# A change to a kernel

A Trainium2 kernel in raw Bass for eight cores. Each change is traced through the code before it is run; then its result is given, and at the end why.

## The inputs

From the reference program:

~~~python
D_MODEL = 1024
BATCH = 1
SEQ = 128
DEPTH = 2
DEC_BATCH = 1
DEC_SEQ = 512
PAST_LEN = 256
GRID_W = 64
HEAD_DIM = 64
RET_HEADS = 4
RWKV_HEADS = 8
MLSTM_HEADS = 4
RET_W = RET_HEADS * HEAD_DIM
RWKV_W = RWKV_HEADS * HEAD_DIM
MLSTM_W = MLSTM_HEADS * HEAD_DIM
MIX_W = RET_W + RWKV_W + MLSTM_W
RWKV_DECAY_RANK = 64
RWKV_A_RANK = 64
RWKV_GATE_RANK = 128
MLSTM_GATES = 2 * 2 * MLSTM_HEADS
RET_IN = 4 * RET_W
RWKV_IN = 3 * RWKV_W + RWKV_DECAY_RANK + RWKV_A_RANK + RWKV_GATE_RANK
MLSTM_IN = 4 * MLSTM_W + MLSTM_GATES
IN_COLS = RET_IN + RWKV_IN + MLSTM_IN
CHUNK = 128
ROPE_BASE = 10000.0
PEER_HEADS = 8
PEER_NKEYS = 128
PEER_EXPERTS = PEER_NKEYS * PEER_NKEYS
PEER_QDIM = 256
PEER_HALF = PEER_QDIM // 2
PEER_TOPK = 16
PEER_BLOCK = 128
DEEPNORM_ALPHA = (2 * DEPTH) ** 0.25
DEEPNORM_BETA = (8 * DEPTH) ** -0.25
LN_EPS = 1e-5
kernel_name = 'hybrid_ret_rwkv7_mlstm_peer_dit_step'
~~~

The reference program's inputs, by name, type and shape, before any split over the cores:

~~~text
x_prompt: float32 [1, 128, 1024]
x_sample: float32 [1, 512, 1024]
c: float32 [1, 1024]
state_ret: float32 [1, 2, 2, 4, 64, 64]
state_rwkv: float32 [1, 2, 2, 8, 64, 64]
state_mlstm_c: float32 [1, 2, 2, 4, 64, 64]
state_mlstm_n: float32 [1, 2, 2, 4, 64]
state_mlstm_m: float32 [1, 2, 2, 4]
c_ctx: float32 [1024]
w_mod: float32 [2, 1024, 6144]
b_mod: float32 [2, 6144]
w_in: float32 [2, 1024, 3856]
w_out: float32 [2, 1024, 1024]
ret_decay: float32 [2, 2, 4]
ret_gn: float32 [2, 2, 256]
rwkv_mu: float32 [2, 1792]
rwkv_w0: float32 [2, 2, 512]
rwkv_w_up: float32 [2, 2, 64, 512]
rwkv_a0: float32 [2, 2, 512]
rwkv_a_up: float32 [2, 2, 64, 512]
rwkv_g_up: float32 [2, 128, 512]
rwkv_kk: float32 [2, 512]
rwkv_ka: float32 [2, 512]
rwkv_rk: float32 [2, 512]
rwkv_gn: float32 [2, 2, 512]
mlstm_conv: float32 [2, 3, 512]
mlstm_gate_bias: float32 [2, 2, 2, 4]
mlstm_gn: float32 [2, 2, 256]
ln1: float32 [2, 2, 1024]
ln2: float32 [2, 2, 1024]
peer_wq: float32 [2, 1024, 2048]
peer_keys: float32 [2, 8, 2, 128, 128]
peer_u: float32 [2, 16384, 1024]
peer_v: float32 [2, 16384, 1024]
~~~

## The kernel

This version passes the check below. Parts that the changes do not touch are left out, as marked.

~~~python
from contextlib import ExitStack
import concourse.bass as bass
from concourse import mybir
P = 128
D_MODEL = 1024
KC = D_MODEL // P
NT = 4
TOK = NT * P
CORES = 8
LAT_CORES = 6
PRE_CORES = CORES - LAT_CORES
OWN_TILES = NT // 2
# ... lines 13 to 31 left out
NB = 64
DENSE = NT - 1
TD = DENSE * P
NBATCH = TD // NB
GRP = 4
NGRP = P // GRP
NPRM = 46
AHEAD = GRP - 1
# ... lines 40 to 58 left out
    def __init__(self, eng, sem, before=0):
        self.eng, self.sem, self.before, self.n = eng, sem, before, 0
# ... lines 61 to 100 left out
def build(nc, D):
    with ExitStack() as ctx:
# ... lines 103 to 115 left out
        row_loaded = [ctx.enter_context(nc.semaphore(f"row{b}_loaded")) for b in range(BUFS_DENSE + BUFS_OWN)]
# ... lines 117 to 182 left out
def normalise(nc, X, hT, modT, first, PS, ident, nt, hi=None, lo=None, columns=None):
    with Phase(nc, "x_loaded stats_ready var_ready root_ready inv_ready norm_ready turned cols_act cols_dve hi_ready lo_ready " + ("cond_loaded silu_ready b_loaded w0_loaded w1_loaded w2_loaded w3_loaded summed mod_kept cols_ready mod_ready" if columns else "")) as ph:
        S = ph.sem
# ... lines 186 to 194 left out
        def cols(t):
            return slice(t * P, (t + 1) * P)
# ... lines 197 to 201 left out
        with nc.Block() as block:
            @block.sync
            def _(sp):
                if columns:
                    sp.dma_start(cond[:], D["cond"]).then_inc(S("cond_loaded"), 16)
                    sp.dma_start(bcol[:], D["b_modT"][0][:, 0:2 * KC]).then_inc(S("b_loaded"), 16)
                    for n in range(KC):
                        if n >= 4:
                            sp.wait_ge(S("summed"), n - 3)
                        sp.dma_start(wm[:, n % 4, :], part_rows(D, 0, 0, n)).then_inc(S(f"w{n % 4}_loaded"), 16)
# ... lines 212 to 214 left out
            def _(dve):
                def add_mod(n):
                    dve.wait_ge(S(f"w{n % 4}_loaded"), 16 * (n // 4 + 1))
# ... lines 218 to 302 left out
def project_in(nc, D, layer, hh, hl, B, edge, modT, gcol, scond, PS, ident, ones):
# ... lines 304 to 324 left out
    with Phase(nc, "prm_loaded c_loaded zeroed p0_loaded p1_loaded m0_loaded m1_loaded m2_loaded hi_ready split acc_ready raw_ready raw2_ready mixed taken key_ready squared "
                   "sums_ready root_wanted root_ready norm_ready spread_ready spread_read silu_done low_done part_ready part_kept part_turned summed mod_kept "
                   "cols_ready mod_ready gate_in gate_abs gate_exp gate_log dve_step") as ph:
        S = ph.sem
# ... lines 329 to 346 left out
        with nc.Block() as block:
            @block.sync
            def _(sp):
                sp.dma_start(prm[:], D["prm"][layer]).then_inc(S("prm_loaded"), 16)
                for i in range(NP):
# ... lines 352 to 358 left out
                    sp.dma_start(piece(raw, i), given).then_inc(S(f"p{i % 2}_loaded"), 16)
# ... lines 360 to 363 left out
                    if 0 <= n < NM:
# ... lines 365 to 367 left out
                        sp.dma_start(wm[:, n % 3, :], D["w_mod"][layer][kc * P:(kc + 1) * P, part * MOD_W:(part + 1) * MOD_W]).then_inc(S(f"m{n % 3}_loaded"), 16)
# ... lines 369 to 434 left out
            def _(act):
                def high(i):
                    if i >= NP:
                        return
                    act.wait_ge(S(f"p{i % 2}_loaded"), 16 * (i // 2 + 1))
# ... lines 440 to 445 left out
                def after(c):
# ... lines 447 to 454 left out
                    elif c in LOWS:
                        rows, f = ((slice(0, 64), ACT.Tanh), (slice(0, P), ACT.Sigmoid))[c - LOWS[0]]
# ... lines 457 to 508 left out
            def _(dve):
# ... lines 510 to 521 left out
                def add_mod(n):
                    dve.wait_ge(S(f"m{n % 3}_loaded"), 16 * (n // 3 + 1))
# ... lines 524 to 594 left out
HEADS = [(h, h // 2, slice(64 * (h % 2), 64 * (h % 2) + 64), 2 * (h % 2) + h // 2) for h in range(4)]
# ... lines 596 to 636 left out
def rwkv_scan(nc, B, W, PS, ident, ones, keep, units, out_tiles):
# ... lines 638 to 643 left out
    with Phase(nc, "dve_step hist_kept " + " ".join(f"{n}{d}" for n in names.split() for d in range(2))) as ph:
        def S(name, d):
            return ph.sem(f"{name}{d}")
# ... lines 647 to 654 left out
        def where(u, d):
            way, t, half = units[u][d]
            return way, t, half, slice(tile_cols(t), tile_cols(t) + P), t < out_tiles
# ... lines 658 to 662 left out
        with nc.Block() as block:
            @block.tensor
            def _(pe):
                def z_round(u, d):
                    way, t, half, cols, _ = where(u, d)
                    free_side(pe, u, "z", d)
                    c = slice(half * HALF_C, (half + 1) * HALF_C)
# ... lines 670 to 707 left out
                def tail_round(u, d):
# ... lines 709 to 713 left out
                    for j in range(2):
                        c = slice(j * P, (j + 1) * P)
# ... lines 716 to 889 left out
            def _(pool):
                def snapshot(u, d):
                    way, _, half, _, _ = where(u, d)
                    js = slice(2 * half, 2 * half + 2)
# ... lines 894 to 909 left out
            def _(dve):
# ... lines 911 to 931 left out
                def start_state(u, d):
                    way, t, half, _, _ = where(u, d)
                    at = NT - 1 - t if way else t
                    for x in range(2):
                        q = slice(64 * x, 64 * x + 64)
# ... lines 937 to 959 left out
                def finish_unit(u, d):
                    way, t, half, _, out = where(u, d)
                    js = slice(2 * half, 2 * half + 2)
# ... lines 963 to 969 left out
                    for x in range(2):
                        q = slice(64 * x, 64 * x + 64)
# ... lines 972 to 1049 left out
def linear(nc, D, layer, B, keep, PS, ident, ones):
# ... lines 1051 to 1054 left out
    before = [max([v for v in range(u) if units[v][1] == units[u][1]], default=None) for u in range(U)]
    cut = [u for u in range(U) if units[u][0] == NT - 1 and units[u][1] == 1]
    H1 = HD + 1
    with Phase(nc, "loaded zeroed lg_ready dist_ready w_ready filled b_ready c_ready cb_ready cb_read g_ready gl_ready chain_done logs_ready sm_ready cs_ready exp_ready "
                   "turned qk_ready k_turned ku_ready kr_ready v_ready s_ready sc_ready sct_turned sct_ready start_ready start_out start_read out_ready out_read "
                   "state_ready num_ready y_done dve_step") as ph:
        S = ph.sem
# ... lines 1062 to 1082 left out
        def span(d):
            return slice(seen[d][0], seen[d][-1] + 1)
        def cols(t):
            return slice(1 + t * P, 1 + (t + 1) * P)
# ... lines 1087 to 1091 left out
        with nc.Block() as block:
# ... lines 1093 to 1098 left out
            def _(pool):
# ... lines 1100 to 1115 left out
                for d in range(2):
                    fill(pool.tensor_copy(ws[:, d, :, 0:4], bc(fret[:, d, 0, :], 1, NT)))
                    for x in range(2):
                        q = slice(HD * x, HD * x + HD)
# ... lines 1120 to 1132 left out
            def _(pe):
# ... lines 1134 to 1147 left out
                def operand(u, h, key):
                    j, q = h // 2, slice(HD * (h % 2), HD * (h % 2) + HD)
# ... lines 1150 to 1156 left out
                def read_start(u):
# ... lines 1158 to 1163 left out
                    for h in range(8):
                        j, q = h // 2, slice(HD * (h % 2), HD * (h % 2) + HD)
# ... lines 1166 to 1256 left out
            def _(dve):
# ... lines 1258 to 1315 left out
                for x in range(2):
                    q = slice(HD * x, HD * x + HD)
# ... lines 1318 to 1351 left out
def mix_out(nc, D, layer, B, src, dst, gcol, PS, ident, ones, sel=None, own_idx=None, own_loaded=None):
    chan, tokm, prm, Y = B["chan"], B["tokm"], B["prm"], B["Y"]
    SEMS = ("x0_loaded x1_loaded w_loaded wo_loaded rk_step rk_ready sil_ready og_ready gb_made gbs_ready heads_ready centred squared hvar_ready hroot_ready "
# ... lines 1355 to 1358 left out
    with Phase(nc, SEMS) as ph:
        S = ph.sem
# ... lines 1361 to 1368 left out
        with nc.Block() as block:
            @block.sync
            def _(sp):
# ... lines 1372 to 1376 left out
                for t in range(0 if own else min(2, nt)):
                    sp.dma_start(x[:, t, :], src[t]).then_inc(S(f"x{t}_loaded"), 16)
                for t in range(outs):
                    if not own and t + 2 < nt:
                        sp.wait_ge(S("var_ready"), t + 1)
                        sp.dma_start(x[:, t % 2, :], src[t + 2]).then_inc(S(f"x{t % 2}_loaded"), 16)
# ... lines 1383 to 1387 left out
            def _(pool):
# ... lines 1389 to 1391 left out
                for t in range(nt):
                    c = slice(tile_cols(t), tile_cols(t) + P)
# ... lines 1394 to 1427 left out
            def _(pe):
# ... lines 1429 to 1439 left out
                def turn(t):
# ... lines 1441 to 1443 left out
                    for k in range(KC):
                        turned, cols = PS[:, 6 + k // 4, (k % 4) * P:(k % 4 + 1) * P], slice(k * P, (k + 1) * P)
# ... lines 1446 to 1476 left out
            def _(dve):
# ... lines 1478 to 1502 left out
                def second(t):
# ... lines 1504 to 1509 left out
                    dve.wait_ge(own_loaded if own else S(f"x{t % 2}_loaded"), 16 * (t // 2) + 16)
# ... lines 1511 to 1529 left out
def route(nc, D, layer, hh, hl, PS, ident, nt, picks, slots=None, following=None):
    with ExitStack() as ctx:
        iota = tile(nc, ctx, "iota", [P, P])
        with ExitStack() as c2:
# ... lines 1534 to 1538 left out
            with Phase(nc, "e_ready exp_ready slots_ready slots_kept turned dve_step u0_loaded u1_loaded uhi_ready u_split h_ready gelu_ready "
# ... lines 1540 to 1552 left out
def queries_own(nc, D, layer, hT, scores, iota, PS):
    BUFS = 4
    with Phase(nc, "k_loaded acc_ready q_ready s_ready s_read " + " ".join(f"w{b}_loaded" for b in range(BUFS))) as ph:
        S = ph.sem
# ... lines 1557 to 1559 left out
        with nc.Block() as block:
            @block.sync
            def _(sp):
                for g in range(16):
                    if g >= BUFS:
                        sp.wait_ge(S("acc_ready"), g - BUFS + 1)
                    sp.dma_start(wt[:, g % BUFS], D["wq"][layer, g]).then_inc(S(f"w{g % BUFS}_loaded"), 16)
# ... lines 1567 to 1570 left out
            def _(pe):
                def queries_of(g):
                    pe.wait_ge(S(f"w{g % BUFS}_loaded"), 16 * (g // BUFS + 1))
# ... lines 1574 to 1604 left out
def queries(nc, D, layer, hh, hl, scores, iota, PS, nt, modT, scond, ones):
    with Phase(nc, "k_loaded wa_loaded wb_loaded hi_ready split acc_ready q_ready s_ready s_read b_loaded m0_loaded m1_loaded m2_loaded summed mod_kept cols_ready mod_ready") as ph:
        S = ph.sem
# ... lines 1608 to 1614 left out
        with nc.Block() as block:
            @block.sync
            def _(sp):
                sp.dma_start(keys[:], D["keys"][layer]).then_inc(S("k_loaded"), 16)
                sp.dma_start(iota[:], D["c_iota"]).then_inc(S("k_loaded"), 16)
                for i in range(0, 8):
                    for b in range(2):
# ... lines 1622 to 1626 left out
                        if n < KC:
                            if n >= 3:
                                sp.wait_ge(S("summed"), 2 * (n - 2))
                            sp.dma_start(wm[:, n % 3, :], part_rows(D, layer + 1, 0, n)).then_inc(S(f"m{n % 3}_loaded"), 16)
# ... lines 1631 to 1682 left out
            def _(dve):
# ... lines 1684 to 1692 left out
                def add_mod(n):
                    dve.wait_ge(S(f"m{n % 3}_loaded"), 16 * (n // 3 + 1))
# ... lines 1695 to 1719 left out
def top_pairs(nc, D, ph, K, scores, slots, picks, iota, PS, ident, nt, ahead):
    S = ph.sem
    NEG = -3.0e38
    with nc.Block() as block:
        def store_ahead(sp, h):
            sp.wait_ge(S("gelu_ready"), h + 1)
            sp.dma_start(D["ahead"][h], K["ge"][:, h % 4, :]).then_inc(S(f"ahead{h % 4}_stored"), 16)
        @block.sync
        def _(sp):
            if ahead:
                for h in range(NGRP):
                    if h >= 2:
                        sp.wait_ge(S("u_split"), h - 1)
                    sp.dma_start(K["u"][:, h % 2, :], D["ut"][h][:, AHEAD, :]).then_inc(S(f"u{h % 2}_loaded"), 16)
                    if h >= 3:
                        store_ahead(sp, h - 3)
                for h in range(NGRP - 3, NGRP):
                    store_ahead(sp, h)
                for b in range(4):
                    sp.wait_ge(S(f"ahead{b}_stored"), 16 * (NGRP // 4))
        @block.gpsimd
        def _(pool):
            for h in range(NGRP if ahead else 0):
                pool.wait_ge(S("uhi_ready"), h + 1)
                pool.tensor_tensor(K["ul"][:, h % 2].rearrange("p k n -> p (k n)"), K["u"][:, h % 2, :],
                                   K["uh"][:, h % 2].rearrange("p k n -> p (k n)").bitcast(F32), ALU.subtract).then_inc(S("u_split"), 1)
        @block.scalar
        def _(act):
# ... lines 1748 to 1750 left out
            def u_hi(h):
                act.wait_ge(S(f"u{h % 2}_loaded"), 16 * (h // 2 + 1))
                if h >= 2:
                    act.wait_ge(S("h_ready"), h - 1)
                act.activation(K["uh"][:, h % 2].rearrange("p k n -> p (k n)"), K["u"][:, h % 2, :], ACT.Copy).then_inc(S("uhi_ready"), 1)
            if ahead:
                u_hi(0)
                for h in range(NGRP):
                    if h + 1 < NGRP:
                        u_hi(h + 1)
                    act.wait_ge(S("h_ready"), h + 1)
                    if h >= 4:
                        act.wait_ge(S(f"ahead{h % 4}_stored"), 16 * (h // 4))
                    act.activation(K["ge"][:, h % 4, :], PS[:, 1 + h % 2, 0:TD], ACT.Gelu).then_inc(S("gelu_ready"), 1)
# ... lines 1765 to 1851 left out
        def _(pe):
            def turn(t):
                pe.wait_ge(S("slots_ready"), t + 1)
                if t:
                    pe.wait_ge(S("slots_kept"), t)
                for i in range(3):
                    mm = pe.transpose(PS[:, 0, i * P:(i + 1) * P], K["sl"][:, i, :], ident[:])
                mm.then_inc(S("turned"), 1)
            if ahead:
                hh, hl = ahead
                for h in range(NGRP):
                    pe.wait_ge(S("u_split"), h + 1)
                    if h >= 2:
                        pe.wait_ge(S("gelu_ready"), h - 1)
                    n = 0
                    for k in range(KC):
                        for wt, x in ((K["uh"], hh), (K["uh"], hl), (K["ul"], hh)):
                            mm = pe.matmul(PS[:, 1 + h % 2, 0:TD], wt[:, h % 2, k, :], x[:, k, 0:TD], start=(n == 0), stop=(n == 3 * KC - 1))
                            n += 1
                    mm.then_inc(S("h_ready"), 1)
                    if h in TURN_AFTER:
                        turn(TURN_AFTER.index(h))
                for t in range(len(TURN_AFTER), nt - 1):
                    turn(t)
    ph.meet()
def spread(nc, D, slots, iota, PS):
    OCT, SETS, BANKS = 8, 4, 7
    ROUNDS = TD // OCT
    QB = NB // 4
    with Phase(nc, "iota_placed first_ready second_ready gated w_ready w_read s0_stored s1_stored") as ph:
        S = ph.sem
        A, Bh = ph.sb("A", [P, SETS, OCT, P]), ph.sb("Bh", [P, SETS, OCT, P])
        Wt = ph.sb("Wt", [P, 2, P, NB])
        ramp = bc(PS[:, BANKS, 0:P], 1, OCT)
        def of_slots(i, r):
            return bc(slots[:, i, r * OCT:(r + 1) * OCT], 2, P)
        with nc.Block() as block:
            @block.vector
            def _(dve):
                dve.wait_ge(S("iota_placed"), 1)
                for r in range(ROUNDS):
                    if r >= SETS:
                        dve.wait_ge(S("w_ready"), 2 * (r - SETS + 1))
                    dve.tensor_tensor(A[:, r % SETS], of_slots(0, r), ramp, ALU.is_equal).then_inc(S("first_ready"), 1)
                    dve.tensor_tensor(Bh[:, r % SETS], of_slots(1, r), ramp, ALU.is_equal).then_inc(S("second_ready"), 1)
            @block.gpsimd
            def _(pool):
                for r in range(ROUNDS):
                    pool.wait_ge(S("first_ready"), r + 1)
                    pool.tensor_tensor(A[:, r % SETS], A[:, r % SETS], of_slots(2, r), ALU.mult).then_inc(S("gated"), 1)
            @block.tensor
            def _(pe):
                for q in range(2 * ROUNDS):
                    r = q // 2
                    pe.wait_ge(S("gated"), r + 1)
                    pe.wait_ge(S("second_ready"), r + 1)
                    if q >= BANKS:
                        pe.wait_ge(S("w_read"), q - BANKS + 1)
                    for i in range(4):
                        t = 4 * (q % 2) + i
                        mm = pe.matmul(PS[:, q % BANKS, i * P:(i + 1) * P], A[:, r % SETS, t, :], Bh[:, r % SETS, t, :], start=True, stop=True)
                    mm.then_inc(S("w_ready"), 1)
            @block.scalar
            def _(act):
                act.activation(PS[:, BANKS, 0:P], iota[:], ACT.Copy).then_inc(S("iota_placed"), 1)
                for q in range(2 * ROUNDS):
                    n, at = q // QB, 4 * (q % QB)
                    if at == 0 and n >= 2:
                        act.wait_ge(S(f"s{n % 2}_stored"), 16 * (n // 2))
                    act.wait_ge(S("w_ready"), q + 1)
                    act.activation(Wt[:, n % 2, :, at:at + 4], PS[:, q % BANKS, :].rearrange("p (t e) -> p e t", t=4), ACT.Copy).then_inc(S("w_read"), 1)
            @block.sync
            def _(sp):
                for n in range(NBATCH):
                    sp.wait_ge(S("w_read"), (n + 1) * QB)
                    sp.dma_start(D["wts"][n], Wt[:, n % 2]).then_inc(S(f"s{n % 2}_stored"), 16)
                for b in range(2):
                    sp.wait_ge(S(f"s{b}_stored"), 16 * (NBATCH // 2))
        ph.meet()
def experts(nc, D, layer, hh, hl, ffn, hrow, picks, row_loaded, PS):
    UB, LAST = 3, GRP - 1
    OT = 2 * DENSE
    HIDDEN = [t for t in range(P) if t % GRP != LAST]
    SEMS = ("u0_loaded u1_loaded u2_loaded v0_loaded v1_loaded g0_loaded g1_loaded a0_loaded a1_loaded uhi_ready u_split vhi_ready v_split h_ready gelu_ready "
            "wf_ready whi_ready w_split tile_done kept dve_step ")
    with Phase(nc, SEMS + GATHERED) as ph:
        S = ph.sem
        u = ph.sb("u", [P, UB, KC * P])
        uh, ul = ph.sb("uh", [P, 2, KC, P], F32R), ph.sb("ul", [P, 2, KC, P], F32R)
        v = ph.sb("v", [P, 2, GRP, D_MODEL])
        vh, vl = ph.sb("vh", [P, 2, D_MODEL], F32R), ph.sb("vl", [P, 2, D_MODEL], F32R)
        g, ga = ph.sb("g", [P, 2, NBATCH, GRP, NB]), ph.sb("ga", [P, 2, TD])
# ... lines 1944 to 1950 stand in the diff
            return HIDDEN.index(t)
        def flat(w):
            return w.rearrange("p k n -> p (k n)")
# ... lines 1954 to 1974 stand in the diff
                    h, n = hid(t), 0
                    pe.wait_ge(S("u_split"), h + 1)
                    if h >= 2:
                        pe.wait_ge(S("gelu_ready"), h - 1)
                    for k in range(KC):
                        for wt, x in ((uh, hh), (uh, hl), (ul, hh)):
                            mm = pe.matmul(PS[:, 6 + h % 2, 0:TD], wt[:, h % 2, k, :], x[:, k, 0:TD], start=(n == 0), stop=(n == 3 * KC - 1))
                            n += 1
                    mm.then_inc(S("h_ready"), 1)
                def outputs(t):
                    pe.wait_ge(S("w_split"), t + 1)
                    pe.wait_ge(S("v_split"), t + 1)
                    for o in range(DENSE):
                        toks, n = slice(o * P, (o + 1) * P), 0
                        for wt, x in ((wh, vh), (wh, vl), (wl, vh)):
                            for c in range(2):
                                mm = pe.matmul(PS[:, 2 * o + c, :], wt[:, t % 2, toks], x[:, t % 2, c * 512:(c + 1) * 512],
                                               start=(t == 0 and n == 0), stop=(t == P - 1 and n == 2))
                            n += 1
                    mm.then_inc(S("tile_done"), 1)
                hidden(0)
                for t in range(P):
                    if t + 1 in HIDDEN:
                        hidden(t + 1)
                    outputs(t)
            @block.scalar
            def _(act):
                def u_hi(t):
                    h = hid(t)
                    act.wait_ge(S(f"u{h % UB}_loaded"), 16 * (h // UB + 1))
                    if h >= 2:
                        act.wait_ge(S("h_ready"), h - 1)
# ... lines 2007 to 2013 stand in the diff
                def gelu(t):
                    h = hid(t)
                    act.wait_ge(S("h_ready"), h + 1)
                    if h >= 2:
                        act.wait_ge(S("wf_ready"), HIDDEN[h - 2] + 1)
                    act.activation(ge[:, h % 2, :], PS[:, 6 + h % 2, 0:TD], ACT.Gelu).then_inc(S("gelu_ready"), 1)
                def w_hi(t):
                    act.wait_ge(S("wf_ready"), t + 1)
                    if t >= 2:
                        act.wait_ge(S("tile_done"), t - 1)
                    act.activation(wh[:, t % 2, :], wf[:, t % 2, :], ACT.Copy).then_inc(S("whi_ready"), 1)
                u_hi(0)
                u_hi(1)
                v_hi(0)
# ... lines 2028 to 2034 stand in the diff
                    if t + 2 in HIDDEN:
                        u_hi(t + 2)
                    if t + 1 in HIDDEN:
                        gelu(t + 1)
                    if t + 1 < P:
                        w_hi(t + 1)
                act.wait_ge(S("tile_done"), P)
                for o in range(OT):
                    act.activation(ffn[:, o // 2, (o % 2) * 512:(o % 2 + 1) * 512], PS[:, o, :], ACT.Copy).then_inc(S("kept"), 1)
                act.wait_ge(S("kept"), OT)
            @block.gpsimd
            def _(pool):
# ... lines 2047 to 2052 stand in the diff
            def _(dve):
                def u_lo(t):
                    h = hid(t)
                    dve.wait_ge(S("uhi_ready"), h + 1)
                    if h >= 2:
                        dve.wait_ge(S("h_ready"), h - 1)
                    dve.tensor_tensor(flat(ul[:, h % 2]), u[:, h % UB, :], flat(uh[:, h % 2]).bitcast(F32), ALU.subtract).then_inc(S("u_split"), 1)
                def v_lo(t):
                    i = t // GRP
                    dve.wait_ge(S("vhi_ready"), t + 1)
                    if t >= 2:
                        dve.wait_ge(S("tile_done"), t - 1)
                    dve.tensor_tensor(vl[:, t % 2, :], v[:, i % 2, t % GRP, :], vh[:, t % 2, :].bitcast(F32), ALU.subtract).then_inc(S("v_split"), 1)
                def weigh(t):
                    i, e = t // GRP, t % GRP
                    if e == LAST:
                        dve.wait_ge(S(f"a{i % 2}_loaded"), 16 * (i // 2 + 1))
                        act = ga[:, i % 2, :]
                    else:
                        dve.wait_ge(S("gelu_ready"), hid(t) + 1)
                        act = ge[:, hid(t) % 2, :]
                    dve.wait_ge(S(f"g{i % 2}_loaded"), 16 * (i // 2 + 1))
                    if t >= 2:
                        dve.wait_ge(S("w_split"), t - 1)
                    dve.tensor_tensor(wf[:, t % 2, :].rearrange("p (n t) -> p n t", t=NB), act.rearrange("p (n t) -> p n t", t=NB),
                                      g[:, i % 2, :, e, :], ALU.mult).then_inc(S("wf_ready"), 1)
                def w_lo(t):
                    dve.wait_ge(S("whi_ready"), t + 1)
                    if t >= 2:
                        dve.wait_ge(S("tile_done"), t - 1)
                    dve.tensor_tensor(wl[:, t % 2, :], wf[:, t % 2, :], wh[:, t % 2, :].bitcast(F32), ALU.subtract).then_inc(S("w_split"), 1)
                expert_numbers(dve, S, Chain(dve, S("dve_step")), W)
                u_lo(0)
                u_lo(1)
                v_lo(0)
                weigh(0)
                w_lo(0)
                for t in range(P):
                    if t + 1 < P:
# ... lines 2092 to 2098 stand in the diff
                        w_lo(t + 1)
                join_sums(dve, S, W)
        ph.meet()
def token_rows(nc, hT, t, hrow, PS, ident):
    with Phase(nc, "turned kept") as ph:
        S = ph.sem
        with nc.Block() as block:
            @block.tensor
            def _(pe):
                for k in range(KC):
                    mm = pe.transpose(PS[:, k // 4, (k % 4) * P:(k % 4 + 1) * P], hT[:, k, t * P:(t + 1) * P], ident[:])
                mm.then_inc(S("turned"), 1)
            @block.scalar
            def _(act):
                act.wait_ge(S("turned"), 1)
                act.activation(hrow[:], PS[:, 0:2, :].rearrange("p b n -> p (b n)"), ACT.Copy).then_inc(S("kept"), 1)
                act.wait_ge(S("kept"), 1)
        ph.meet()
GATHERED = "index_ready dots dots_gelu weight_ready added acc_zero "
def gather_tiles(ph, hrow, picks, out, row_loaded):
    bufs = len(row_loaded)
    W = {n: ph.sb("x_" + n, [P, P]) for n in ("number", "dot", "weight")}
    W |= {"index": ph.sb("x_index", [P, P], U32), "ring": ph.sb("x_ring", [P, bufs, D_MODEL]), "sum": ph.sb("x_sum", [P, D_MODEL])}
    W |= {"hrow": hrow, "picks": picks, "out": out, "bufs": bufs, "row_loaded": row_loaded}
    return W
def fetch_row(pool, S, D, W, n):
    b, free = n % W["bufs"], n - W["bufs"] + 1
    if free > 0:
        pool.wait_ge(S("dots"), min(free, P))
    if free > P:
        pool.wait_ge(S("added"), free - P)
    where = bass.IndirectOffsetOnAxis(W["index"][:, n % P:n % P + 1], 0)
    pool.indirect_dma_start(W["ring"][:, b, :], None, D["pu" if n < P else "pv"], where).then_inc(W["row_loaded"][b], 16)
def expert_numbers(dve, S, ch, W):
    ch(dve.memset(W["dot"][:], 0.0))
    ch(dve.scalar_tensor_tensor(W["number"][:], W["picks"][:, 0, :], float(P), W["picks"][:, 1, :], ALU.mult, ALU.add))
    dve.tensor_copy(W["index"][:], W["number"][:]).then_inc(S("index_ready"), 1)
def dot_gelu(act, S, W):
    act.wait_ge(S("dots"), P)
    act.activation(W["dot"][:], W["dot"][:], ACT.Gelu).then_inc(S("dots_gelu"), 1)
def use_row(dve, S, W, n):
    b = n % W["bufs"]
    row = W["ring"][:, b, :]
    if n == P:
        dve.wait_ge(S("dots_gelu"), 1)
        dve.tensor_tensor(W["weight"][:], W["dot"][:], W["picks"][:, 2, :], ALU.mult).then_inc(S("weight_ready"), 1)
        dve.wait_ge(S("weight_ready"), 1)
        dve.wait_ge(S("acc_zero"), 2)
    dve.wait_ge(W["row_loaded"][b], 16 * (n // W["bufs"] + 1))
    if n < P:
        dve.tensor_tensor_reduce(row, row, W["hrow"][:], 1.0, 0.0, ALU.mult, ALU.add, W["dot"][:, n:n + 1]).then_inc(S("dots"), 1)
    else:
        s = n - P
        acc = (W["out"], W["sum"][:])[s % 2]
        if s >= 2:
            dve.wait_ge(S("added"), s - 1)
        dve.scalar_tensor_tensor(acc, row, W["weight"][:, s:s + 1], acc, ALU.mult, ALU.add).then_inc(S("added"), 1)
def join_sums(dve, S, W):
    dve.wait_ge(S("added"), P)
    dve.tensor_tensor(W["out"], W["out"], W["sum"][:], ALU.add).then_inc(S("added"), 1)
    dve.wait_ge(S("added"), P + 1)
def gathered(nc, D, hrow, picks, out, row_loaded, PS, ident):
    BUFS = len(row_loaded)
    with Phase(nc, "turned kept index_ready zeroed h_hi h_lo one_ready told dots gelu_ready weight_ready added") as ph:
        S = ph.sem
        number, index = ph.sb("x_number", [P, P]), ph.sb("x_index", [P, P], U32)
        second, gate = ph.sb("x_second", [P, P]), ph.sb("x_gate", [P, P])
        ring = ph.sb("x_ring", [P, BUFS, 2 * D_MODEL])
        hi, lo = ph.sb("x_hi", [P, D_MODEL], F32R), ph.sb("x_lo", [P, D_MODEL], F32R)
        one = ph.sb("x_one", [P, P], F32R)
        dot, act_of = ph.sb("x_dot", [P, OWN]), ph.sb("x_act", [P, OWN])
        spot = ph.sb("x_spot", [P, 2, 2 * OWN])
        told = lambda n: PS[:, 2 * (n % 2):2 * (n % 2) + 2, :].rearrange("p b n -> p (b n)")
        sums = PS[0:OWN, 4:6, :]
        u_row = lambda n: ring[:, n % BUFS, 0:D_MODEL]
        v_row = lambda n, c: ring[:, n % BUFS, D_MODEL + c * 512:D_MODEL + (c + 1) * 512]
        with nc.Block() as block:
            @block.gpsimd
            def _(pool):
                pool.memset(spot[:], 0.0).then_inc(S("zeroed"), 1)
# ... lines 2179 to 2226 left out
            def _(act):
# ... lines 2228 to 2234 left out
                for n in range(OWN):
                    act.wait_ge(S("dots"), n + 1)
                    act.activation(act_of[:, n:n + 1], dot[:, n:n + 1], ACT.Gelu).then_inc(S("gelu_ready"), 1)
                    act.wait_ge(S("gelu_ready"), n + 1)
# ... lines 2239 to 2244 left out
        S = ph.sem
# ... lines 2246 to 2367 left out
def layouts(np, I):
# ... lines 2369 to 2381 left out
    A["ut"] = I["peer_u"][0].reshape(P, NGRP, GRP, KC, P).transpose(1, 4, 2, 3, 0)
    A["pu"], A["pv"] = I["peer_u"][0], I["peer_v"][0]
# ... lines 2384 to 2386 left out
SCRATCH = {"x_work": (NT, P, D_MODEL), "x_own": (1, P, D_MODEL), "wts": (NBATCH, P, P, NB), "ahead": (NGRP, P, TD)}
# ... lines 2388 to 2391 left out
    I = {n: np.asarray(a) for n, a in inputs.items()}
# ... lines 2393 to 2395 left out
    D = {n: nc.dram_tensor(n, a.shape, U32 if n == "c_own" else F32, kind="ExternalInput").ap() for n, a in maps[0].items()}
# ... lines 2397 to 2416 left out
~~~

## The check

Each version is built for the chip and then run in the instruction-level simulator with its race detector on. The run must end, and the outputs must be finite and agree with the reference within bounds. A version can fail by a data race, a semaphore race, a deadlock, NaN or inf, wrong values, a read of memory that it has not written, or a refusal by the build. The simulator fills memory that was never written with NaN and refuses most reads of bytes that still belong to an earlier tile.

## Change 1, to the kernel above

~~~diff
--- before.py
+++ after.py
@@ -1944,7 +1944,9 @@
         ge, wf = ph.sb("ge", [P, 2, TD]), ph.sb("wf", [P, 2, TD])
         wh, wl = ph.sb("wh", [P, 2, TD], F32R), ph.sb("wl", [P, 2, TD], F32R)
         W = gather_tiles(ph, hrow, picks, ffn[:, DENSE, :], row_loaded)
-        ROWS = 2
+        LATE = 8
+        def rows_until(t):
+            return max(0, 2 * P * (t - LATE) // (P - LATE))
         ut, wts = D["ut"], D["wts"]
         pv = D["pv"].rearrange("(a e) n -> a e n", a=P)
         def hid(t):
@@ -1954,21 +1956,34 @@
         with nc.Block() as block:
             @block.sync
             def _(sp):
-                for i in range(NGRP):
+                def load_u(t):
+                    h = hid(t)
+                    if h >= UB:
+                        sp.wait_ge(S("u_split"), h - UB + 1)
+                    sp.dma_start(u[:, h % UB, :], ut[t // GRP][:, t % GRP, :]).then_inc(S(f"u{h % UB}_loaded"), 16)
+                def load_table(i):
+                    b, group = i % 2, slice(i * GRP, (i + 1) * GRP)
+                    if i >= 2:
+                        sp.wait_ge(S("wf_ready"), (i - 1) * GRP)
+                    sp.dma_start(g[:, b], wts[:, :, group, :].rearrange("n p e t -> p n e t")).then_inc(S(f"g{b}_loaded"), 16)
+                    sp.dma_start(ga[:, b, :], D["ahead"][i]).then_inc(S(f"a{b}_loaded"), 16)
+                load_u(0)
+                sp.dma_start(v[:, 0, 0:1], pv[:, 0:1, :]).then_inc(S("v0_loaded"), 16)
+                load_u(1)
+                load_table(0)
+                for t in range(1, GRP):
+                    sp.dma_start(v[:, 0, t:t + 1], pv[:, t:t + 1, :]).then_inc(S("v0_loaded"), 16)
+                    if t + 1 < LAST:
+                        load_u(t + 1)
+                for i in range(1, NGRP):
                     b, group = i % 2, slice(i * GRP, (i + 1) * GRP)
                     for t in range(i * GRP, i * GRP + LAST):
-                        h = hid(t)
-                        if h >= UB:
-                            sp.wait_ge(S("u_split"), h - UB + 1)
-                        sp.dma_start(u[:, h % UB, :], ut[i][:, t % GRP, :]).then_inc(S(f"u{h % UB}_loaded"), 16)
+                        load_u(t)
                         if t % GRP == 0:
                             if i >= 2:
                                 sp.wait_ge(S("v_split"), (i - 1) * GRP)
                             sp.dma_start(v[:, b], pv[:, group, :]).then_inc(S(f"v{b}_loaded"), 16)
-                            if i >= 2:
-                                sp.wait_ge(S("wf_ready"), (i - 1) * GRP)
-                            sp.dma_start(g[:, b], wts[:, :, group, :].rearrange("n p e t -> p n e t")).then_inc(S(f"g{b}_loaded"), 16)
-                            sp.dma_start(ga[:, b, :], D["ahead"][i]).then_inc(S(f"a{b}_loaded"), 16)
+                            load_table(i)
             @block.tensor
             def _(pe):
                 def hidden(t):
@@ -2007,7 +2022,8 @@
                     act.activation(flat(uh[:, h % 2]), u[:, h % UB, :], ACT.Copy).then_inc(S("uhi_ready"), 1)
                 def v_hi(t):
                     i = t // GRP
-                    act.wait_ge(S(f"v{i % 2}_loaded"), 16 * (i // 2 + 1))
+                    landed = t + 1 if i == 0 else i // 2 + (GRP if i % 2 == 0 else 1)
+                    act.wait_ge(S(f"v{i % 2}_loaded"), 16 * landed)
                     if t >= 2:
                         act.wait_ge(S("tile_done"), t - 1)
                     act.activation(vh[:, t % 2, :], v[:, i % 2, t % GRP, :], ACT.Copy).then_inc(S("vhi_ready"), 1)
@@ -2028,7 +2044,7 @@
                 gelu(0)
                 w_hi(0)
                 for t in range(P):
-                    if ROWS * t == P:
+                    if t > LATE and rows_until(t) == P:
                         dot_gelu(act, S, W)
                     if t + 1 < P:
                         v_hi(t + 1)
@@ -2047,6 +2063,7 @@
                 for acc in (W["out"], W["sum"][:]):
                     pool.memset(acc, 0.0).then_inc(S("acc_zero"), 1)
                 pool.wait_ge(S("index_ready"), 1)
+                pool.wait_ge(S("v0_loaded"), 32)
                 for n in range(2 * P):
                     fetch_row(pool, S, D, W, n)
             @block.vector
@@ -2092,7 +2109,7 @@
                         v_lo(t + 1)
                     if t + 2 in HIDDEN:
                         u_lo(t + 2)
-                    for n in range(ROWS * t, ROWS * (t + 1)):
+                    for n in range(rows_until(t), rows_until(t + 1)):
                         use_row(dve, S, W, n)
                     if t + 1 < P:
                         weigh(t + 1)
~~~

### Trace

1. The hunks, in order.
 - Setup: `ROWS = 2` becomes `LATE = 8` and `rows_until(t)`.
 - SP: `load_u` and `load_table` are factored out. Group 0 of `v` is loaded as four one-expert DMAs, all on `v0_loaded`. Later groups keep one DMA each.
 - ScalarE: `v_hi` waits for `16 * landed`; the `dot_gelu` trigger changes.
 - Pool: a new wait, `v0_loaded` at 32, precedes the fetches.
 - VectorE: the rows used per trip follow `rows_until`.

2. Row schedule. `rows_until(t) = max(0, 256 * (t - 8) // 120)`.
 - For t = 0..8 it is 0. For t = 9 it is 256 // 120 = 2, so trip 8 uses rows 0 and 1.
 - For t = 67 it is 15104 // 120 = 125. For t = 68 it is 15360 // 120 = 128. For t = 69 it is 130.
 - For t = 128 it is 256.
 Adjacent ranges meet, so rows 0 to 255 are each used once, and `join_sums` can reach `added` = P.

3. Can `dot_gelu` be missed, repeated or deadlocked? `t > LATE and rows_until(t) == P` holds only at t = 68. It waits for `dots` = 128. VectorE uses rows 125 to 127 in trip 67, whose earlier `v_lo(68)` and `u_lo(69)` need `vhi_ready` and `uhi_ready` from ScalarE trip 67, already issued ahead of `dot_gelu`. VectorE meets row 128 in trip 68 and waits for `dots_gelu`. Its earlier `v_lo(69)` waits for a `v_hi(69)` that follows `dot_gelu`, which is free by then. No cycle.

4. Does the gather ring stall? Pool fills the `bufs` slots, then waits on `dots` or `added`. VectorE starts at trip 8 without needing more than the first rows, and `fetch_row(n)` waits for use n - bufs, which comes before use n. The sequence is the same, only later. The `row_loaded` counts per slot are unchanged.

5. SP issue order for group 0. `load_u(0)`, `load_u(1)` and `load_u(2)` have h = 0, 1, 2, below UB = 3, so none waits. `load_table(0)` has i = 0, no wait. In the loop, t = 1 issues v expert 1 and `load_u(2)`; t = 2 and t = 3 issue only v, since 3 < LAST = 3 is false. Every tile of u, v, g and ga for group 0 is written under its own name. SP then goes to i = 1, where `load_u(4)` has h = 3 and waits for `u_split` = 1; `load_u(5)` waits for 2 and `load_u(6)` for 3. None depends on a later SP load, so no deadlock arises.

6. Shapes and reuse. `v[:, 0, t:t+1]` is [128, 1, 1024], and `pv[:, t:t+1, :]` has the same shape. For i = 2, `load_table(2)` waits for `wf_ready` = 4, after the last read of g and ga slot 0. The v load waits for `v_split` = 4, after `v_hi(3)` and `v_lo(3)` have read slot 0. The overwrites are closed.

7. Totals of `v0_loaded`. Group 0 contributes 64. Group 2 makes 80, and `landed` = 1 + 4 = 5 gives 80. Group 4: 2 + 4 = 6 gives 96. Group 30: 15 + 4 = 19 gives 304, and 64 + 15 * 16 = 304. Odd groups: i = 1 gives 16, i = 31 gives 15 + 1 = 16 times 16 = 256, the sixteenth load. The counts are right as totals.

8. Do the intermediate counts say which DMA has landed? ScalarE `v_hi(0)` waits for 16 and then reads `v[:, 0, 0, :]`. `v_hi(1)` waits for 32, `v_hi(2)` for 48, `v_hi(3)` for 64. The increments come from four SP DMAs. Between the first and the second, SP issues `load_u(1)` and the two DMAs of `load_table(0)`, all without a wait. Between the second and the fourth stands only `load_u(2)`, which has no wait. Nothing makes SP wait for the first v DMA before it issues the second, so all four may be in flight on one semaphore.
 The Trainium skill's DMA page says each engine's share posts its own +1, completion is not FIFO per issuing queue, and two DMAs in flight that share one semaphore let a wait pass on the later one's early increments. So, taken by itself, `v0_loaded` >= 16 can be met with, say, 12 increments from expert 0 and 4 from expert 1, while some partitions of expert 0 are unwritten. The same holds for 32 and 48. Taken by itself, only 64 is unambiguous.

9. Does some other wait close this? `v_hi(0)` follows `u_hi(0)` and `u_hi(1)`, which wait on `u0_loaded` and `u1_loaded`; those name other DMAs and order nothing about v experts 1 to 3. `v_hi(1)` comes after `w_hi(0)`, which needs `wf_ready`, thus `g0_loaded` and `a0_loaded`; again separate DMAs. ScalarE's waits do not gate SP's issue of v experts 1 to 3. For the waits at 32 and 48 nothing closes it.

10. Pool's wait `v0_loaded` >= 32 is likewise met by any mix of the four DMAs. Pool reads no v there, so it only delays the fetches, but it is a second wait with ambiguous increments.

11. Compared with the rest: every printed per-slot load (u by three semaphores, g, ga, v of later groups, `ahead` by four) has SP wait for a consumer before the next increment on that semaphore. Group 0 of v is the one place that breaks this.

12. Weighing. The row schedule, the counts, the buffer reuse and the issue order close. The fault is the set of waits at 32 and 48 on `v0_loaded` with up to four unordered DMAs posting to it; it is present on every schedule as an ambiguous wait, even where the data would happen to land in time. The race detector is expected to report the semaphore before any wrong value is compared. The remaining doubt is whether it treats DMAs of one queue as ordered.

Verdict before the run: it fails with a semaphore race (chance of passing: 9 in 100).

### Result

The version failed with a semaphore race.

~~~text
SemaphoreRace: Pool (I-19331) waits for semaphore $196 v0_loaded_12527 >= 32, which can be met by SP (I-12573) (incremented it to 16), SP (I-12577) (incremented it to 32) and also by SP (I-12579) (incremented it to 48), SP (I-12580) (incremented it to 64): on hardware the wait may pass after either.
~~~

## Trying a fix

Steps 8 and 10 found this fault. Pool (I-19331) is the wait at 32 on `v0_loaded`; the four SP instructions, I-12573 to I-12580, are group 0's one-expert loads, at 16 to 64. ScalarE's waits at 32 and 48 share the slip. Each load needs its own semaphore.

~~~diff
--- before.py
+++ after.py
@@ -1934,5 +1934,5 @@
     HIDDEN = [t for t in range(P) if t % GRP != LAST]
     SEMS = ("u0_loaded u1_loaded u2_loaded v0_loaded v1_loaded g0_loaded g1_loaded a0_loaded a1_loaded uhi_ready u_split vhi_ready v_split h_ready gelu_ready "
-            "wf_ready whi_ready w_split tile_done kept dve_step ")
+            "wf_ready whi_ready w_split tile_done kept dve_step e1_loaded e2_loaded e3_loaded ")
     with Phase(nc, SEMS + GATHERED) as ph:
         S = ph.sem
@@ -1973,5 +1973,5 @@
                 load_table(0)
                 for t in range(1, GRP):
-                    sp.dma_start(v[:, 0, t:t + 1], pv[:, t:t + 1, :]).then_inc(S("v0_loaded"), 16)
+                    sp.dma_start(v[:, 0, t:t + 1], pv[:, t:t + 1, :]).then_inc(S(f"e{t}_loaded"), 16)
                     if t + 1 < LAST:
                         load_u(t + 1)
@@ -2023,6 +2023,6 @@
                 def v_hi(t):
                     i = t // GRP
-                    landed = t + 1 if i == 0 else i // 2 + (GRP if i % 2 == 0 else 1)
-                    act.wait_ge(S(f"v{i % 2}_loaded"), 16 * landed)
+                    name = f"e{t}" if 0 < t < GRP else f"v{i % 2}"
+                    act.wait_ge(S(f"{name}_loaded"), 16 * (i // 2 + 1))
                     if t >= 2:
                         act.wait_ge(S("tile_done"), t - 1)
@@ -2064,5 +2064,6 @@
                     pool.memset(acc, 0.0).then_inc(S("acc_zero"), 1)
                 pool.wait_ge(S("index_ready"), 1)
-                pool.wait_ge(S("v0_loaded"), 32)
+                pool.wait_ge(S("v0_loaded"), 16)
+                pool.wait_ge(S("e1_loaded"), 16)
                 for n in range(2 * P):
                     fetch_row(pool, S, D, W, n)
~~~

Experts 1 to 3 now post 16 each on `e1_loaded` to `e3_loaded`; `v0_loaded` holds 16 for expert 0 and gains 16 per even group. Group 2's load waits for `v_split` = 4, which follows `v_hi(0)`'s wait for the first 16, so Pool's wait at 16 is safe too. Group 30 waits for 256, the full total. The new risks are three more semaphores and a second fault so far hidden; both look small. Chance of passing: 88 in 100.

The patched version passed the check.

The check found no race, deadlock or wrong value with the split loads and the late rows; the patched version was not run on a chip. It cures the fault: each early wait has one possible source, and the four loads may still overlap. It costs three semaphores. "Each load needs its own semaphore" is too strong: SP could also wait for each load's full count before it issues the next, but the loads would then no longer overlap. No run tested one hunk alone.

## Why change 1 failed

The rule is in the Trainium skill's DMA page: a DMA's engines post their increments independently, so two DMAs in flight on one semaphore let a wait pass on a mixture. Before the change each group was one DMA per slot, and SP waited for `v_split` before the next one on that slot. The reported Pool wait guards no read of `v`, but ScalarE's partial waits do; by that page a chip could read stale experts there (not run).

The trace in hindsight. Step 8 decided it, by finding that nothing makes SP pause among the four DMAs, so that 32 and 48 are ambiguous and 64 is not; step 9 excluded other waits for these two. Step 10 had the wait that the message names and judged rightly that no `v` data hangs on it. One detail of step 9 is false: `weigh(0)` has e = 0, not LAST, so `wf_ready` = 1 needs `gelu_ready` and `g0_loaded` but not `a0_loaded`, which is first waited for in `weigh(3)`. The step's conclusion stands, since neither semaphore orders the loads of `v` experts 1 to 3. The result settles step 12's doubt: the detector does not order these DMAs of one queue by issue. Steps 2, 3, 5 and 6 are in keeping with the patched version, which keeps the row schedule, SP's issue order and the table loads, and passed. It replaces the `landed` counts of step 7 for the even groups, so its run does not test those; they recount correctly as totals.

To carry over. When one load is split into several DMAs so that a consumer can start early, check that each DMA that is waited for separately has its own semaphore, or that each later DMA on a shared one is ordered after the partial wait or after the increments that the wait counts. Where the DMAs may be in flight together, only their full total is safe by itself on a shared semaphore.
